# Moving layer 1's late adaptive-modulation sums into layer 0's down projection and layer 1's linear-attention projections

A Trainium2 kernel in Tile, reviewed for correctness before it was run.

## The reference

~~~python
import jax
import jax.numpy as jnp
from jax import lax
import numpy as np
D_MODEL = 1024
BATCH = 1
SEQ = 1024
DEPTH = 2
GRID_W = 64
CTX_LEN = 256
HEAD_DIM = 64
GLA_HEADS = 4
NA_HEADS = 6
SWA_HEADS = 6
SWA_KV_HEADS = 2
GLA_W = GLA_HEADS * HEAD_DIM
NA_W = NA_HEADS * HEAD_DIM
SWA_W = SWA_HEADS * HEAD_DIM
SWA_KV_W = SWA_KV_HEADS * HEAD_DIM
MIX_WIDTH = GLA_W + NA_W + SWA_W
GLA_RANK = 16
GLA_TAU = 16.0
GLA_CHUNK = 64
NA_KH = 8
NA_KW = 16
NA_QW = 16
NA_CB = NA_KW + NA_QW
SWA_WINDOW = 128
SWA_BLOCK = 128
ROPE_THETA = 10000.0
NORM_EPS = 1e-6
D_FF = -(-8 * D_MODEL // (3 * 256)) * 256
IN_SPLITS = (GLA_W, GLA_W, GLA_W, GLA_W, GLA_RANK, GLA_RANK, NA_W, NA_W, NA_W, SWA_W, SWA_KV_W, SWA_KV_W)
IN_WIDTH = sum(IN_SPLITS)
kernel_name = 'hybrid_parallel_head_groups_dit'
def rms_norm(x, g):
    xf = x.astype(jnp.float32)
    y = xf * lax.rsqrt(jnp.mean(xf * xf, axis=-1, keepdims=True) + NORM_EPS)
    return (y * g.astype(jnp.float32)).astype(x.dtype)
def split_cols(p):
    bounds = [int(b) for b in np.cumsum(IN_SPLITS)[:-1]]
    return jnp.split(p, bounds, axis=-1)
def split_heads(a, n_heads):
    return a.reshape(a.shape[:-1] + (n_heads, HEAD_DIM))
def axial_rope(n_tokens):
    t = jnp.arange(n_tokens, dtype=jnp.int32)
    row = (t // GRID_W).astype(jnp.float32)
    col = (t % GRID_W).astype(jnp.float32)
    n_freq = HEAD_DIM // 4
    inv_freq = ROPE_THETA ** (-jnp.arange(n_freq, dtype=jnp.float32) / n_freq)
    ang = jnp.concatenate([row[:, None] * inv_freq, col[:, None] * inv_freq], axis=-1)
    return jnp.cos(ang), jnp.sin(ang)
def apply_rope(a, cos, sin):
    half = HEAD_DIM // 2
    af = a.astype(jnp.float32)
    a1, a2 = af[..., :half], af[..., half:]
    cs = cos[None, :, None, :]
    sn = sin[None, :, None, :]
    return jnp.concatenate([a1 * cs - a2 * sn, a1 * sn + a2 * cs], axis=-1).astype(a.dtype)
def gla_heads(a):
    B, T, _ = a.shape
    return a.reshape(B, T, GLA_HEADS, HEAD_DIM).transpose(0, 2, 1, 3)
def gla_log_decay(z_low, w2, b2):
    z = (z_low @ w2 + b2).astype(jnp.float32)
    return gla_heads(jax.nn.log_sigmoid(z) / GLA_TAU)
def gla_chunked(q, k, v, log_a, s0):
    B, H, T, dk = q.shape
    dv = v.shape[-1]
    n = T // GLA_CHUNK
    def chunks(a):
        return a.astype(jnp.float32).reshape(B, H, n, GLA_CHUNK, a.shape[-1])
    qc, kc, vc, la = chunks(q), chunks(k), chunks(v), chunks(log_a)
    b = jnp.cumsum(la, axis=3)
    b_last = b[:, :, :, -1:, :]
    q_in = qc * jnp.exp(b)
    k_in = kc * jnp.exp(-b)
    k_end = kc * jnp.exp(b_last - b)
    lower = jnp.tril(jnp.ones((GLA_CHUNK, GLA_CHUNK), dtype=bool))
    a_intra = jnp.where(lower, jnp.einsum('bhncd,bhnsd->bhncs', q_in, k_in), 0.0)
    o_intra = jnp.einsum('bhncs,bhnse->bhnce', a_intra, vc)
    chunk_state = jnp.einsum('bhnsd,bhnse->bhnde', k_end, vc)
    chunk_decay = jnp.exp(b_last[:, :, :, 0, :])
    def step(state, inp):
        dec, cs = inp
        return dec[..., None] * state + cs, state
    s_final, s_enter = lax.scan(step, s0, (jnp.moveaxis(chunk_decay, 2, 0), jnp.moveaxis(chunk_state, 2, 0)))
    o_inter = jnp.einsum('bhncd,nbhde->bhnce', q_in, s_enter)
    o = (o_intra + o_inter).reshape(B, H, T, dv).astype(v.dtype)
    return o, s_final
def gla_final_state(k, v, log_a):
    A = jnp.cumsum(log_a.astype(jnp.float32), axis=2)
    w = jnp.exp(A[:, :, -1:, :] - A)
    return jnp.einsum('bhtd,bhte->bhde', k.astype(jnp.float32) * w, v.astype(jnp.float32))
def gla_output(o, g, norm_g):
    B, H, T, dv = o.shape
    o = rms_norm(o.transpose(0, 2, 1, 3), norm_g.reshape(H, dv))
    return o.reshape(B, T, H * dv) * jax.nn.silu(g)
def gla_mixer(parts, parts_c, wa2_f, ba_f, wa2_b, ba_b, norm_g, need_ctx_out):
    q, k, v, g, za_f, za_b = parts
    qc, kc, vc, gc, zac_f, zac_b = parts_c
    scale = HEAD_DIM ** -0.5
    def flip(a):
        return jnp.flip(a, axis=2)
    K_c, V_c = gla_heads(kc), gla_heads(vc)
    la_cf = gla_log_decay(zac_f, wa2_f, ba_f)
    la_cb = gla_log_decay(zac_b, wa2_b, ba_b)
    if need_ctx_out:
        Q_c = gla_heads(qc) * scale
        zeros = jnp.zeros(K_c.shape[:2] + (HEAD_DIM, HEAD_DIM), jnp.float32)
        oc_f, s_f = gla_chunked(Q_c, K_c, V_c, la_cf, zeros)
        oc_b, s_b = gla_chunked(flip(Q_c), flip(K_c), flip(V_c), flip(la_cb), zeros)
        yc = gla_output(oc_f + flip(oc_b), gc, norm_g)
    else:
        s_f = gla_final_state(K_c, V_c, la_cf)
        s_b = gla_final_state(flip(K_c), flip(V_c), flip(la_cb))
        yc = None
    Q, K, V = gla_heads(q) * scale, gla_heads(k), gla_heads(v)
    o_f, _ = gla_chunked(Q, K, V, gla_log_decay(za_f, wa2_f, ba_f), s_f)
    o_b, _ = gla_chunked(flip(Q), flip(K), flip(V), flip(gla_log_decay(za_b, wa2_b, ba_b)), s_b)
    y = gla_output(o_f + flip(o_b), g, norm_g)
    return y, yc
def context_attention(qc, kc, vc, sink):
    B, L, Hq, dh = qc.shape
    Hkv = kc.shape[2]
    G = Hq // Hkv
    s = jnp.einsum('bqhgd,bkhd->bhgqk', qc.reshape(B, L, Hkv, G, dh), kc).astype(jnp.float32) * dh ** -0.5
    if sink is None:
        p = jax.nn.softmax(s, axis=-1)
    else:
        s_sink = jnp.broadcast_to(sink.astype(jnp.float32).reshape(1, Hkv, G, 1, 1), s.shape[:-1] + (1,))
        p = jax.nn.softmax(jnp.concatenate([s, s_sink], axis=-1), axis=-1)[..., :-1]
    o = jnp.einsum('bhgqk,bkhd->bqhgd', p.astype(vc.dtype), vc)
    return o.reshape(B, L, Hq * dh)
def neighborhood_attention(q, k, v, kc, vc, rpb):
    B, T, H, dh = q.shape
    rows = T // GRID_W
    kh = min(NA_KH, rows)
    ncb = GRID_W // NA_QW
    r = np.arange(rows)
    row_idx = np.clip(r - kh // 2, 0, rows - kh)[:, None] + np.arange(kh)[None, :]
    q_cols = np.arange(GRID_W).reshape(ncb, NA_QW)
    win_start = np.clip(q_cols - NA_KW // 2, 0, GRID_W - NA_KW)
    col_idx = np.clip(np.arange(ncb) * NA_QW - NA_KW // 2, 0, GRID_W - NA_CB)[:, None] + np.arange(NA_CB)[None, :]
    key_col = col_idx[:, None, :]
    valid = (key_col >= win_start[:, :, None]) & (key_col < win_start[:, :, None] + NA_KW)
    dr = row_idx - r[:, None] + NA_KH - 1
    dc = np.clip(key_col - q_cols[:, :, None] + NA_KW - 1, 0, 2 * NA_KW - 2)
    bias = rpb.astype(jnp.float32)[:, dr[:, None, None, :, None], dc[None, :, :, None, :]]
    bias = jnp.where(valid[None, None, :, :, None, :], bias, -jnp.inf)
    q_blk = q.reshape(B, rows, ncb, NA_QW, H, dh)
    k_grid = k.reshape(B, rows, GRID_W, H, dh)
    v_grid = v.reshape(B, rows, GRID_W, H, dh)
    ri = row_idx[:, None, :, None]
    ci = col_idx[None, :, None, :]
    k_blk = k_grid[:, ri, ci]
    v_blk = v_grid[:, ri, ci]
    scale = dh ** -0.5
    s_loc = jnp.einsum('brnqhd,brnkchd->bhrnqkc', q_blk, k_blk).astype(jnp.float32) * scale + bias
    n_loc = kh * NA_CB
    s_loc = s_loc.reshape(s_loc.shape[:5] + (n_loc,))
    s_ctx = jnp.einsum('brnqhd,blhd->bhrnql', q_blk, kc).astype(jnp.float32) * scale
    p = jax.nn.softmax(jnp.concatenate([s_loc, s_ctx], axis=-1), axis=-1)
    p_loc = p[..., :n_loc].reshape(p.shape[:5] + (kh, NA_CB)).astype(v.dtype)
    p_ctx = p[..., n_loc:].astype(vc.dtype)
    o = (jnp.einsum('bhrnqkc,brnkchd->brnqhd', p_loc, v_blk)
         + jnp.einsum('bhrnql,blhd->brnqhd', p_ctx, vc))
    return o.reshape(B, T, H * dh)
def sliding_window_attention(q, k, v, kc, vc, sink):
    B, T, Hq, dh = q.shape
    Hkv = k.shape[2]
    G = Hq // Hkv
    bs = SWA_BLOCK
    nb = T // bs
    qb = q.reshape(B, nb, bs, Hkv, G, dh)
    pad = ((0, 0), (bs, bs), (0, 0), (0, 0))
    kp, vp = jnp.pad(k, pad), jnp.pad(v, pad)
    idx = np.arange(nb)[:, None] * bs + np.arange(3 * bs)[None, :]
    kb, vb = kp[:, idx], vp[:, idx]
    kpos = idx - bs
    qpos = np.arange(T).reshape(nb, bs)
    valid = ((np.abs(qpos[:, :, None] - kpos[:, None, :]) <= SWA_WINDOW)
             & (kpos[:, None, :] >= 0) & (kpos[:, None, :] < T))
    scale = dh ** -0.5
    s_loc = jnp.einsum('bnqhgd,bnkhd->bhgnqk', qb, kb).astype(jnp.float32) * scale
    s_loc = jnp.where(valid, s_loc, -jnp.inf)
    s_ctx = jnp.einsum('bnqhgd,blhd->bhgnql', qb, kc).astype(jnp.float32) * scale
    s_sink = jnp.broadcast_to(sink.astype(jnp.float32).reshape(1, Hkv, G, 1, 1, 1), s_loc.shape[:-1] + (1,))
    p = jax.nn.softmax(jnp.concatenate([s_loc, s_ctx, s_sink], axis=-1), axis=-1)
    n_loc = 3 * bs
    L = kc.shape[1]
    p_loc = p[..., :n_loc].astype(v.dtype)
    p_ctx = p[..., n_loc:n_loc + L].astype(vc.dtype)
    o = (jnp.einsum('bhgnqk,bnkhd->bnqhgd', p_loc, vb)
         + jnp.einsum('bhgnql,blhd->bnqhgd', p_ctx, vc))
    return o.reshape(B, T, Hq * dh)
def token_mixers(h, hc, w_in, w_out, wa2_f, ba_f, wa2_b, ba_b, gla_norm, na_rpb, swa_sink, cos, sin, need_ctx_out):
    p = split_cols(h @ w_in)
    pc = split_cols(hc @ w_in)
    y_gla, yc_gla = gla_mixer(p[0:6], pc[0:6], wa2_f, ba_f, wa2_b, ba_b, gla_norm, need_ctx_out)
    nq, nk, nv = (split_heads(a, NA_HEADS) for a in p[6:9])
    nkc, nvc = split_heads(pc[7], NA_HEADS), split_heads(pc[8], NA_HEADS)
    y_na = neighborhood_attention(nq, nk, nv, nkc, nvc, na_rpb)
    sq = apply_rope(split_heads(p[9], SWA_HEADS), cos, sin)
    sk = apply_rope(split_heads(p[10], SWA_KV_HEADS), cos, sin)
    sv = split_heads(p[11], SWA_KV_HEADS)
    skc, svc = split_heads(pc[10], SWA_KV_HEADS), split_heads(pc[11], SWA_KV_HEADS)
    y_swa = sliding_window_attention(sq, sk, sv, skc, svc, swa_sink)
    y = jnp.concatenate([y_gla, y_na, y_swa], axis=-1) @ w_out
    if not need_ctx_out:
        return y, None
    yc_na = context_attention(split_heads(pc[6], NA_HEADS), nkc, nvc, None)
    yc_swa = context_attention(split_heads(pc[9], SWA_HEADS), skc, svc, swa_sink)
    yc = jnp.concatenate([yc_gla, yc_na, yc_swa], axis=-1) @ w_out
    return y, yc
def swiglu(h, w_gate, w_up, w_down):
    return (jax.nn.silu(h @ w_gate) * (h @ w_up)) @ w_down
def setup_inputs(seed: int = 0) -> dict:
    key = jax.random.key(seed)
    ks = jax.random.split(key, 24)
    f32 = jnp.float32
    D = D_MODEL
    def nrm(k, shape, s):
        return jax.random.normal(k, shape, f32) * s
    return {
        'x': nrm(ks[0], (BATCH, SEQ, D), 1.0),
        'c': nrm(ks[1], (BATCH, D), 1.0),
        'ctx': nrm(ks[2], (BATCH, CTX_LEN, D), 1.0),
        'c_ctx': nrm(ks[3], (D,), 1.0),
        'w_mod': nrm(ks[4], (DEPTH, D, 6 * D), 0.5 * D ** -0.5),
        'b_mod': nrm(ks[5], (DEPTH, 6 * D), 0.02),
        'norm_mix': 1.0 + nrm(ks[6], (DEPTH, D), 0.05),
        'norm_ffn': 1.0 + nrm(ks[7], (DEPTH, D), 0.05),
        'w_in': nrm(ks[8], (DEPTH, D, IN_WIDTH), D ** -0.5),
        'gla_wa2_f': nrm(ks[9], (DEPTH, GLA_RANK, GLA_W), GLA_RANK ** -0.5),
        'gla_ba_f': nrm(ks[10], (DEPTH, GLA_W), 0.5),
        'gla_wa2_b': nrm(ks[11], (DEPTH, GLA_RANK, GLA_W), GLA_RANK ** -0.5),
        'gla_ba_b': nrm(ks[12], (DEPTH, GLA_W), 0.5),
        'gla_norm': 1.0 + nrm(ks[13], (DEPTH, GLA_W), 0.05),
        'na_rpb': nrm(ks[14], (DEPTH, NA_HEADS, 2 * NA_KH - 1, 2 * NA_KW - 1), 0.1),
        'swa_sink': nrm(ks[15], (DEPTH, SWA_HEADS), 0.5),
        'w_out': nrm(ks[16], (DEPTH, MIX_WIDTH, D), MIX_WIDTH ** -0.5),
        'w_gate': nrm(ks[17], (DEPTH, D, D_FF), D ** -0.5),
        'w_up': nrm(ks[18], (DEPTH, D, D_FF), D ** -0.5),
        'w_down': nrm(ks[19], (DEPTH, D_FF, D), D_FF ** -0.5),
        'final_norm': 1.0 + nrm(ks[20], (D,), 0.05),
    }
def reference(x, c, ctx, c_ctx, w_mod, b_mod, norm_mix, norm_ffn, w_in, gla_wa2_f, gla_ba_f, gla_wa2_b, gla_ba_b,
              gla_norm, na_rpb, swa_sink, w_out, w_gate, w_up, w_down, final_norm):
    T = x.shape[1]
    cos, sin = axial_rope(T)
    s_lat = jax.nn.silu(c)
    s_ctx = jax.nn.silu(c_ctx)
    xc = ctx
    for i in range(DEPTH):
        need_ctx_out = i < DEPTH - 1
        mod = (s_lat @ w_mod[i] + b_mod[i])[:, None, :]
        mod_c = s_ctx @ w_mod[i] + b_mod[i]
        sh1, sc1, g1, sh2, sc2, g2 = jnp.split(mod, 6, axis=-1)
        sh1c, sc1c, g1c, sh2c, sc2c, g2c = jnp.split(mod_c, 6, axis=-1)
        h = rms_norm(x, norm_mix[i]) * (1.0 + sc1) + sh1
        hc = rms_norm(xc, norm_mix[i]) * (1.0 + sc1c) + sh1c
        y, yc = token_mixers(h, hc, w_in[i], w_out[i], gla_wa2_f[i], gla_ba_f[i], gla_wa2_b[i], gla_ba_b[i],
                             gla_norm[i], na_rpb[i], swa_sink[i], cos, sin, need_ctx_out)
        x = x + g1 * y
        h = rms_norm(x, norm_ffn[i]) * (1.0 + sc2) + sh2
        x = x + g2 * swiglu(h, w_gate[i], w_up[i], w_down[i])
        if need_ctx_out:
            xc = xc + g1c * yc
            hc = rms_norm(xc, norm_ffn[i]) * (1.0 + sc2c) + sh2c
            xc = xc + g2c * swiglu(hc, w_gate[i], w_up[i], w_down[i])
    return rms_norm(x, final_norm)
_drawn_inputs = setup_inputs
def setup_inputs(seed=0):
    import zlib
    import numpy as np
    out = dict(_drawn_inputs(seed))
    spreads = {}
    factors = {'norm_mix': 3.772,
     'gla_wa2_f': 3.36,
     'gla_wa2_b': 3.295,
     'gla_norm': 7.884,
     'na_rpb': 8.0,
     'swa_sink': 8.0,
     'norm_ffn': 6.167}
    for name, (base, spread) in spreads.items():
        noise = np.random.default_rng([zlib.crc32(name.encode()), seed]).standard_normal(out[name].shape)
        drawn = base * np.exp(spread * noise) if base else spread * noise
        out[name] = jnp.asarray(drawn.astype(out[name].dtype))
    for name, factor in factors.items():
        out[name] = (out[name] * factor).astype(out[name].dtype)
    return out
~~~

## The kernel before

This version passed the check below.

Parts that the change does not touch are left out, as marked.

~~~python
import math
from contextlib import ExitStack
import numpy as np
import concourse.bass as bass
import concourse.tile as tile
from concourse import mybir
from concourse.masks import make_identity
from concourse._compat import with_exitstack
F32 = mybir.dt.float32
F32R = mybir.dt.float32r
I32 = mybir.dt.int32
AF = mybir.ActivationFunctionType
ALU = mybir.AluOpType
AX = mybir.AxisListType
PSUM = bass.MemoryType.PSUM
DRAM = bass.MemoryType.DRAM
D = 1024
KD = 8
T = 1024
C = 256
N = T + C
DEPTH = 2
FF = 2816
NF = FF // 128
EPS = 1e-6
BIG = 1e30
B0, B1, BC = (0, 512), (512, 512), (1024, 256)
KR = (4, 16)
RP_H, RP_W = 23, 63
# ... lines 30 to 76 left out
def hybrid_layers(ctx: ExitStack, tc: tile.TileContext, A, K, out):
    nc = tc.nc
    V, S, G, PE, SY = nc.vector, nc.scalar, nc.gpsimd, nc.tensor, nc.sync
    cst = ctx.enter_context(tc.tile_pool(name="cst", bufs=1))
    big = ctx.enter_context(tc.tile_pool(name="big", bufs=1))
    wp = ctx.enter_context(tc.tile_pool(name="wp", bufs=1))
    wk = ctx.enter_context(tc.tile_pool(name="wk", bufs=1))
    sm = ctx.enter_context(tc.tile_pool(name="sm", bufs=8))
    ps = ctx.enter_context(tc.tile_pool(name="ps", bufs=1, space=PSUM))
    dr = ctx.enter_context(tc.tile_pool(name="dr", bufs=1, space=DRAM))
# ... lines 87 to 90 left out
    def t_h(s, dt=F32R):
        return big.tile([128, N], dt, tag="h", name=nm(s), bufs=16)
    def t_s(s, dt=F32):
        return big.tile([128, N], dt, tag="s5", name=nm(s), bufs=9)
    def t_w2(s, shape=(128, 512), dt=F32):
        return wk.tile(list(shape), dt, tag="w2", name=nm(s), bufs=6)
    def t_ev(s):
        return wk.tile([128, 512], F32, tag="ev", name=nm(s), bufs=3)
    def t_rt(s):
        return wk.tile([128, 112], F32, tag="rt", name=nm(s), bufs=2)
    def t_p(s):
        return wk.tile([128, 640], F32, tag="p5", name=nm(s), bufs=4)
    def p_a(s):
        return ps.tile([128, 512], F32, tag="pa", name=nm(s), bufs=2)
    def p_b(s):
        return ps.tile([128, 512], F32, tag="pb", name=nm(s), bufs=3)
    def p_c(s):
        return ps.tile([128, 512], F32, tag="pc", name=nm(s), bufs=3)
# ... lines 109 to 112 left out
    def small(s, w=1):
        return sm.tile([128, w], F32, tag=f"s{w}", name=nm(s), bufs=7)
    ident = cst.tile([128, 128], F32, name="ident")
    make_identity(nc, ident)
    ones = cst.tile([128, 1], F32, name="ones")
    G.memset(ones, 1.0)
    mhalf = cst.tile([128, 1], F32, name="mhalf")
# ... lines 120 to 132 left out
    pv = cst.tile([128, 64], F32, name="pv")
    bmT = cst.tile([128, 96], F32, name="bmT")
# ... lines 135 to 137 left out
    sT = cst.tile([128, KD, 32], F32, name="sT")
# ... lines 139 to 142 left out
    swam = cst.tile([128, 384], F32, name="swam")
    bones = cst.tile([128, 2], F32, name="bones")
    tri = cst.tile([128, 2, 128], F32, name="tri")
    zsel = cst.tile([112, 2], F32, name="zsel")
# ... lines 147 to 151 left out
    modT = [cst.tile([128, 2, 48], F32, name=f"modT{l}") for l in range(DEPTH)]
    av = [cst.tile([128, 2, 2, 8], F32, name=f"av{l}") for l in range(DEPTH)]
    fq = cst.tile([128, 40], F32, name="fq")
    wz = [None] * DEPTH
    nsink = [cst.tile([128, 6], F32, name=f"nsink{l}") for l in range(DEPTH)]
    qsc = cst.tile([128, 1], F32, name="qsc")
    G.memset(qsc[0:64], -0.125)
    G.memset(qsc[64:128], 1.0)
    xD = [dr.tile([128, KD, N], F32, name=f"xD{l}") for l in range(DEPTH)]
    xmD = [dr.tile([128, N], F32, name=f"xmD{k}") for k in range(KD)]
    aD = [dr.tile([128, N], F32, name=f"aD{f}") for f in range(NF)]
    yD = [[dr.tile([D, n], F32, name=f"yD{l}_{o}") for (o, n) in (B0, B1, BC)] for l in range(DEPTH)]
    vswD = [dr.tile([N, 128], F32, name=f"vswD{l}") for l in range(DEPTH)]
    vcD = [dr.tile([C, 384], F32, name=f"vcD{l}") for l in range(DEPTH)]
    vD = [dr.tile([T, 384], F32, name=f"vD{l}") for l in range(DEPTH)]
    naD = [[dr.tile([2, 128, N], F32, name=f"naD{l}_{i}") for i in range(6)] for l in range(DEPTH)]
    swD = [[dr.tile([2, 128, N], F32, name=f"swD{l}_{i}") for i in range(4)] for l in range(DEPTH)]
    sgD = [[dr.tile([128, N], F32, name=f"sgD{l}_{i}") for i in range(2)] for l in range(DEPTH)]
    laD = [[dr.tile([128, N], F32, name=f"laD{l}_{i}") for i in range(4)] for l in range(DEPTH)]
    rpD = [dr.tile([6, RP_H, RP_W], F32, name=f"rpD{l}") for l in range(DEPTH)]
    def t_raw(name, shape, dt=F32):
        return wp.tile(shape, dt, tag="wr", name=nm(name), bufs=2)
    def run(gen):
        for _ in gen:
            pass
    def merge(a, b, na, nb, drain=True):
        live = [True, True]
        while live[0] or (drain and live[1]):
            for i, (g, n) in enumerate(((a, na), (b, nb))):
                for _ in range(n):
                    if live[i]:
# ... lines 183 to 187 left out
                        yield r
    def seq(*gens):
        for g in gens:
            yield from g
    def split(raw, name, shape, engine=V):
        h = wp.tile(shape, F32R, tag="wx", name=nm(name + "h"), bufs=8)
        S.activation(h, raw, AF.Copy)
        l = wp.tile(shape, F32R, tag="wx", name=nm(name + "l"), bufs=8)
# ... lines 196 to 246 left out
    def modulation(l, u0, u1, alloc, bank):
# ... lines 248 to 257 left out
        for u in range(u0, u1):
            mac = wk.tile([128, 128], F32, tag="mac", name=nm("mac"), bufs=1)
# ... lines 260 to 350 left out
    def prep(l):
# ... lines 352 to 362 left out
        wz[l] = cst.tile([112, 4, 128], F32R, tag="wz", name=nm("wz"))
# ... lines 364 to 381 left out
        SY.dma_start(rpD[l][:, 4:19, 16:47], rv.rearrange("h (a b) -> h a b", b=31))
    def gla(l, hh, hl, ctx_out, before, given):
        w_in = A["w_in"][l]
        vt = [t_s("gv"), t_s("gv")]
# ... lines 386 to 417 left out
        for o, n in blks:
            tp = p_b("zt")
            for j in range(n // 128):
                t = o // 128 + j
                pt = either(p_a, p_c, "gvp")
                proj_tok(ws, hh, hl, t, pt, 0, 288)
                with tc.high_priority(600):
# ... lines 425 to 437 left out
            for i in range(4):
# ... lines 439 to 445 left out
                if o == 1024 and i == 0:
                    with tc.issue_after(silu[-1].ins):
                        silu.append(S.preload_act_table_set("natural_log_exp_and_others"))
                with tc.issue_after(silu[-1].ins):
                    S.activation(la[:, :n], la[:, :n], AF.Exp, scale=-1.0)
# ... lines 451 to 454 left out
        def chain():
            state = [[None, None], [None, None]]
            for d, blk, visit in ((0, BC, 0), (1, BC, 1), (0, B0, 0), (1, B1, 0), (0, B1, 1), (1, B0, 1)):
                for p in range(2):
                    state[p][d] = yield from gla_block(l, p, d, blk, visit, qT[p], kT[p], oT[p], vtile,
                                                       state[p][d], ctx_out or blk is not BC)
        def finish():
            fb = blks if ctx_out else blks[1:]
# ... lines 463 to 491 left out
    def gla_block(l, p, d, blk, visit, qT, kT, oT, vtile, st_in, full):
# ... lines 493 to 499 left out
        bv = bp[:, :n].rearrange("p (a b) -> p a b", b=64)
        last = 63 if d == 0 else 0
        dec = small("dec", 8)
        S.activation(dec[:, :nch], bv[:, :, last], AF.Exp, scale=1.0 / 16)
        if full:
            qi, ki = t_w2("qi"), t_w2("ki")
# ... lines 506 to 509 left out
        bl = small("bl", 8)
        V.tensor_copy(bl[:, :nch], bv[:, :, last])
        ke = t_w2("ke")
        V.tensor_tensor(ke[:, :n].rearrange("p (a b) -> p a b", b=64),
# ... lines 514 to 534 left out
        sx = wk.tile([128, 7, 64], F32, tag="sx", name=nm("sx"), bufs=2)
        st_out = wk.tile([128, 64], F32, tag="gst", name=nm("gst"), bufs=6)
        enter, cur = {}, st_in
        for i, c in enumerate(order):
            nxt = st_out if i == nch - 1 else sx[:, i, :]
            enter[c] = cur
            if cur is None:
                V.tensor_copy(nxt, csv(c))
            else:
# ... lines 544 to 561 left out
        for c in range(nch):
            if enter[c] is not None:
                for h in range(2):
                    r = slice(64 * h, 64 * h + 64)
# ... lines 566 to 587 left out
    def store_parts(dst, src, o, n, scale, grid=False):
        hi, lo = t_ev("hi"), t_ev("lo")
        hr, lr = hi.bitcast(F32R), lo.bitcast(F32R)
        if grid:
# ... lines 592 to 602 left out
    def swa_proj(l, hh, hl, ctx_out):
        w_in = A["w_in"][l]
        for g in range(2):
            ws = wtok(w_in, ((2208 + 192 * g, 192), (2592 + 64 * g, 64), (2720 + 64 * g, 64)), (2, 3) if g == 0 else ())
            for o, n in (BC, B0, B1):
                sts = []
                for j in range(n // 128):
                    t = o // 128 + j
                    pt = p_a("swp")
                    c0 = 0
                    if o == 1024 and not ctx_out:
# ... lines 614 to 616 left out
                    with tc.high_priority(600):
                        tm = t_ev("swtm")
                        S.activation(tm[:, 256:320], pt[:, 256:320], AF.Copy)
                        SY.dma_start(vswD[l][t * 128:(t + 1) * 128, 64 * g:64 * g + 64], tm[:, 256:320])
# ... lines 621 to 631 left out
                        else:
                            if c0:
                                G.memset(st[:, 128:192], 0.0)
                            V.tensor_copy(st[:, c0:256], pt[:, c0:256])
                    sts.append(st)
                    yield
                for i in range(1 if o == 1024 and not ctx_out else 0, 2):
                    tt = p_a("tab")
                    for j, st in enumerate(sts):
                        PE.transpose(tt[:, j * 128:(j + 1) * 128], st[:, 128 * i:128 * i + 128], ident)
                    with tc.high_priority(600):
                        store_parts(swD[l][2 * g + i], tt, o, n, qsc if i else -0.125)
    def nv_proj(l, hh, hl):
        w_in = A["w_in"][l]
        ws = wtok(w_in, ((1824, 384),), (3,))
        for t in range(10):
            pt = p_a("nvp")
            proj_tok(ws, hh, hl, t, pt, 0, 384)
            ev = t_ev("nvev")
            S.activation(ev[:, :384], pt[:, :384], AF.Copy)
            dst = vD[l][t * 128:(t + 1) * 128, :] if t < 8 else vcD[l][(t - 8) * 128:(t - 7) * 128, :]
            SY.dma_start(dst, ev[:, :384])
            yield
    def nqk_proj(l, hh, hl, ctx_out):
        w_in = A["w_in"][l]
        for p in range(3):
            for qk in range(2):
                w = wcols(w_in, 1056 + 384 * qk + 128 * p)
                for blk in (BC, B0, B1):
                    o, n = blk
                    if blk is BC and qk == 0 and not ctx_out:
                        continue
                    pt = p_a("nqk")
                    proj_T(w, hh, hl, blk, pt)
                    store_parts(naD[l][2 * p + qk], pt, o, n, 1.0 if qk else -0.125, qk == 0 and blk is not BC)
                    yield
    def make_q(src, r0, nn, alloc):
# ... lines 669 to 681 left out
    def softmax_pair(nl, emit_loc, emit_ctx, bias, nsk, m, sums):
        sc = p_c("sc")
        pr = [t_p("P") if nsk is not None else wp.tile([128, 640], F32, tag="wx", name=nm("P"), bufs=8)
# ... lines 685 to 688 left out
        for i in range(2 if nl else 0):
            sl.append(p_c("sl"))
            emit_loc(i, sl[i][:, 0:nl])
        for i in range(2):
            V.tensor_scalar(pr[i][:, nl:nl + 256], sc[:, i * 256:(i + 1) * 256], 1.0,
                            BIG if nsk is None else nsk[:, i:i + 1], ALU.mult, ALU.min, accum_out=m[:, i:i + 1])
            if nl:
                V.tensor_tensor_reduce(out=pr[i][:, 0:nl], in0=sl[i][:, 0:nl], in1=bias(i), scale=1.0,
                                       scalar=m[:, i:i + 1], op0=ALU.add, op1=ALU.min, accum_out=m[:, i:i + 1])
        for i in range(2):
            P = pr[i][:, 0:nl + 256]
# ... lines 700 to 707 left out
    def turn_pair(pr, nck, banks):
        res = []
        for g, c in enumerate(range(0, nck, 2)):
# ... lines 711 to 719 left out
            else:
                V.tensor_copy(pT[:, :w * 256], tp[:, :w * 256])
            res.append(pT)
        return res
    def pv_pair(pT, nck, vfun, op):
        for c in range(nck):
            for i in range(2):
                o = ((c % 2) * 2 + i) * 128
                line[:] = [PE.matmul(op[64 * i:64 * i + 64], vfun(i, c), pT[c // 2][:, o:o + 128],
                                     start=(c == 0), stop=(c == nck - 1), tile_position=(0, 64 * i))]
    def denominators(mins, sums, nt, nsk=None, grid=False):
        bc = t_w2("bc")
        n = 128 * nt
        rr = small("rr", 8)
        if nsk is not None:
            e = small("e", 8)
            V.tensor_tensor(e[:, :2 * nt].rearrange("p (j h) -> p j h", h=2),
# ... lines 737 to 760 left out
    def pipeline(tiles):
        late = []
        def step(scores=None):
            if scores is None or len(late) == 2:
                turns, values = late.pop(0)
                behind(turns)
# ... lines 767 to 771 left out
        for scores, turns, values in tiles:
            step(scores)
            late.append((turns, values))
            yield
        while late:
            step()
    def swa_mix(l, ctx_out):
# ... lines 779 to 782 left out
        def tile(pair, qs, nsk, b, i, jt, nt, box):
# ... lines 784 to 789 left out
            def scores():
                if jt == 0:
                    box["m"], box["sums"] = small("m", 8), small("sums", 8)
                box[jt] = softmax_pair(
                    nl,
                    lambda a, dst: qk(dst, qs[a], ks[pair[a][0]], qsl, lambda x: x[:, lo * 128:hi * 128]),
                    lambda a, dst: qk(dst, qs[a], ks[pair[a][0]], qsl, lambda x: x[:, T:N]),
                    lambda a: swam[:, m0:m0 + nl], nsk,
                    box["m"][:, 2 * jt:2 * jt + 2], box["sums"][:, 2 * jt:2 * jt + 2])
            def vf(a, c):
# ... lines 800 to 827 left out
    CS = (0, 8, 24, 32)
    PAT = (0, 1, 1, 2)
    PCOL = (16, 8, 0)
    def na_mix(l, ctx_out):
# ... lines 832 to 834 left out
        def tile(p, qs, ks, half, n, nt, gms, vw, box):
# ... lines 836 to 841 left out
            def scores():
                if n == 0:
                    box["m"], box["sums"] = small("m", 8), small("sums", 8)
                box[n] = softmax_pair(
                    0 if ctx_tile else 384,
                    lambda j, dst: qk(dst, qs[j], ks[j], qsl, ksl),
                    lambda j, dst: qk(dst, qs[j], ks[j], qsl, lambda x: x[:, T:N]),
                    lambda j: gms[j][:, PAT[n] * 384:(PAT[n] + 1) * 384],
                    None, box["m"][:, 2 * n:2 * n + 2], box["sums"][:, 2 * n:2 * n + 2])
            def vf(a, c):
                if c < 3 and not ctx_tile:
# ... lines 853 to 856 left out
            def turns():
                box[n] = turn_pair(box[n], 2 if ctx_tile else 5, (p_a, p_a, p_b))
                if n == nt - 1:
                    box["ys"] = denominators(box["m"], box["sums"], nt, grid=not ctx_tile)
# ... lines 861 to 869 left out
        def tiles():
            for p in range(3):
# ... lines 872 to 879 left out
                if ctx_out:
                    box = {}
                    for n in range(2):
                        yield tile(p, qs, ks, 2, n, 2, None, vw, box)
                gts = []
                for i in range(2):
                    gt = t_raw("gt", [128, 16, 48])
                    h = 2 * p + i
                    t = rpD[l]
                    for r in range(8):
                        src = bass.AP(tensor=t.tensor, offset=t.offset + h * RP_H * RP_W + r * RP_W,
                                      ap=[[1, 16], [RP_W, 16], [1, 48]])
                        SY.dma_start(gt[16 * r:16 * r + 16], src)
                    gts.append(gt)
                for half in range(2):
                    gms = []
                    for i in range(2):
# ... lines 897 to 899 left out
                        for pi in range(3):
                            v = gm[:, pi * 384:(pi + 1) * 384].rearrange("p (a b) -> p a b", b=32)
                            G.tensor_tensor(v, v, rev(gts[i], (15 - a0) * 48 + 47 - PCOL[pi], [[-48, 12], [-1, 32]]),
                                            ALU.add)
                        gms.append(gm)
                    box = {}
                    for n in range(4):
                        yield tile(p, qs, ks, half, n, 4, gms, vw, box)
        return pipeline(tiles())
    def out_proj(l, blks):
# ... lines 910 to 917 left out
        def part(grp):
# ... lines 919 to 924 left out
            for m in range(KD):
                w = wcols(A["w_out"][l], 128 * m)
                for o, n in grp:
                    pt = either(p_a, p_c, "op")
                    proj_T(w, yh, yl, (o, n), pt)
                    v = 1 if o == 1024 else 0
# ... lines 931 to 934 left out
                yield
        run(part(blks[:-1]))
        def norms():
            for blk in blks[:-1]:
# ... lines 939 to 941 left out
                for k in range(KD):
                    xv = x[k][:, blk[0]:blk[0] + blk[1]]
                    if blk == BC:
                        modulate(l, 1, xv, r[:, :C], k, yh, yl, blk, False)
                    else:
                        scaled(l, xv, r, k, yh, yl, blk)
                    yield
        run(merge(part(blks[-1:]), norms(), 1, 2))
        return x, yh, yl, block_rstd(ss, blks[-1])
    def scaled(l, xv, rs, k, hh, hl, blk):
# ... lines 952 to 958 left out
    def t_x(s, dt=F32R):
        return wp.tile([128, 2, 512], dt, tag="wx", name=nm(s), bufs=8)
# ... lines 961 to 963 left out
    def token_sums(l, x, yh, yl, rs, ops, ctx_too):
# ... lines 965 to 969 left out
        db = sm.tile([128, 4], F32, tag="db", name=nm("db"), bufs=1)
# ... lines 971 to 976 left out
        def low(v, b, dst):
            V.scalar_tensor_tensor(dst[1], v, b, dst[0].bitcast(F32), ALU.add, ALU.subtract)
        last = None
        for k in range(4):
            scale(k)
            v11, v12 = half(x[k], 0), half(x[k], 1)
            V.tensor_tensor(v11, v12, v11, ALU.subtract)
        for k in range(4):
            ops["t1"][k] = [half(yh[k], 1), half(yl[k], 1)]
            S.activation(ops["t1"][k][0], half(x[k], 0), AF.Copy)
            last = V.tensor_tensor(ops["t1"][k][1], half(x[k], 0), ops["t1"][k][0].bitcast(F32), ALU.subtract)
        yield
        b2 = [modT[l][:, 0, 28 + k:29 + k] for k in range(4)]
        for k in range(4):
            with tc.issue_after(last.ins):
                scale(k + 4)
            v12, v22 = half(x[k], 1), half(x[k + 4], 1)
# ... lines 994 to 1021 left out
    def gates_seven(l, x, yh, yl, rs, ctx_too):
        order = ("b11", "b21", "t1", "t3", "t2", "b22", "t4")
        jobs = [(f, w) for f in range(0, NF, 2) for w in ("w_gate", "w_up")]
        early = 3 if ctx_too else 4
        ops = {w: [None] * 4 for w in order}
        for k in range(4):
            ops["b11"][k] = [yh[k][:, 0:512], yl[k][:, 0:512]]
            ops["b21"][k] = [yh[k + 4][:, 0:512], yl[k + 4][:, 0:512]]
        def load(f, name, i):
            t = t_raw("wr", [128, KD, 128])
            c0 = 128 * (f + i)
            SY.dma_start(t, A[name][l][:, c0:c0 + 128].rearrange("(k p) f -> p k f", p=128))
# ... lines 1034 to 1063 left out
        feed = weights()
        ready = [next(feed) for _ in range(3)]
        def take():
            w = ready.pop(0)
            new = next(feed, None)
            if new is not None:
                ready.append(new)
            return [[t.rearrange("p (k f) -> p k f", f=128)[:, k] for t in w] for k in range(4)]
        def product(i, bank, start):
# ... lines 1073 to 1086 left out
        def context_done(j, i, bank):
            f = jobs[j][0] + i
            if j % 2 == 0:
                c = wk.tile([128, 7, 64], F32, tag="sx", name=nm("gc"), bufs=2)
                gates[j, "c", i] = c = c.rearrange("p a b -> p (a b)")[:, 0:C]
                S.activation(c, bank[:, 0:C], AF.Silu)
                return
            c = t_ev("uc")[:, 0:C]
            V.tensor_tensor(c, gates.pop((j - 1, "c", i)), bank[:, 0:C], ALU.mult)
            SY.dma_start(aD[f][:, T:N], c)
        gates = {}
        def result(j, i):
            c = t_ev("us") if j % 2 else t_p("gs")[:, 0:512]
            gates[j, i] = c
            return c
# ... lines 1102 to 1126 left out
        for j in range(2):
            held[j] = first_products(j, p_a("q1"), p_b("q2"))
            first_sum(j, *held[j])
            if j == 0:
                next(sums)
        held[2] = first_products(2, p_c("q1"), p_b("q2"))
        next(sums)
        if early == 4:
            held[3] = first_products(3, p_b("q1"), p_b("q2"))
        run(sums)
        for j in range(len(jobs)):
            if j < early:
                pa, pb = held.pop(j)
            else:
                pa, pb = first_products(j, p_a("q1"), p_b("q2"))
            if j not in (0, 1):
                first_sum(j, pa, pb)
# ... lines 1144 to 1168 left out
    def modulation_behind(l, u0, u1, row, sums, wide, ahead, every):
        nu, nv = u1 - u0, 2 if u0 == 0 else 1
        part = wk.tile([128, 128], F32, tag="mac", name=nm("mpart"), bufs=1)
        pv4 = part[:, 0:16 * nu * nv].rearrange("p (v b) -> p v b", v=nv)
        todo = [(u, k) for u in range(u0, u1) for k in range(KD)]
        def rows():
            for u, k in todo:
                r = row("wm")[:, 0:512]
                G.dma_start(r, A["w_mod"][l, 128 * k:128 * k + 128, 512 * u:512 * u + 512])
                yield r
        feed, ready, acc = rows(), [], None
        for u, k in todo:
            while len(ready) < ahead:
                r = next(feed, None)
                if r is None:
                    break
                ready.append(r)
            r = ready.pop(0)
            if k == 0:
                acc = sums()
            for v in range(nv):
                if k == 0:
                    V.tensor_scalar(acc[v], r, sT[:, k, v:v + 1], None, ALU.mult)
                else:
                    V.scalar_tensor_tensor(acc[v], r, sT[:, k, v:v + 1], acc[v], ALU.mult, ALU.add)
# ... lines 1194 to 1215 left out
            V.scalar_tensor_tensor(av[l][:, w, v], modT[l][:, v, 24 * w + 8:24 * w + 16], 1.0,
                                   pv[:, 16 + 16 * w + 8 * l:24 + 16 * w + 8 * l], ALU.add, ALU.mult)
        yield
    def down_next(l):
        def sums(m, hs, n, pt):
            for f0 in range(0, NF, KD):
                nf = min(KD, NF - f0)
                r = t_raw("wr", [128, KD, 128])
                SY.dma_start(r[:, 0:nf], A["w_down"][l][128 * f0:128 * (f0 + nf), 128 * m:128 * m + 128]
                             .rearrange("(k p) f -> p k f", p=128))
                w = split(r[:, 0:nf], "wd", [128, nf, 128])
                for f in range(f0, f0 + nf):
                    for q, (i, b) in enumerate(((0, 0), (0, 1), (1, 0))):
                        PE.matmul(pt[:, 0:n], w[i][:, f - f0, :], hs[f][b], start=(f == 0 and q == 0),
                                  stop=(f == NF - 1 and q == 2))
        def take(f, o, n, dst):
            r = t_w2("ar")[:, 0:n]
            G.dma_start(r, aD[f][:, o:o + n])
            halve(dst, r)
            return dst
        def block(blk, hs, xs, aside, steps):
            o, n = blk
            v = 1 if blk == BC else 0
            ss = t_w2("ss")[:, 0:n]
            for m in range(KD):
                SY.dma_start(xs[m], xmD[m][:, o:o + n])
            for m in range(KD):
                pt = either(p_a, p_b, "pd")
                sums(m, hs, n, pt)
                V.scalar_tensor_tensor(xs[m], pt[:, 0:n], modT[l][:, v, 40 + m:41 + m], xs[m], ALU.mult, ALU.add)
                if blk != BC:
                    S.dma_start(xD[l + 1][:, m, o:o + n], xs[m])
                if m == 0:
                    S.activation(ss, xs[m], AF.Square)
                else:
                    sq = t_ev("sq")[:, 0:n]
                    S.activation(sq, xs[m], AF.Square)
                    V.tensor_tensor(ss, ss, sq, ALU.add)
                if m in steps:
                    for _ in range(steps[m]):
                        next(aside, None)
            return token_rstd(ss, n)
        def sums_of():
            t = t_x("macc", F32)
            return [t[:, 0], t[:, 1]]
        aside = modulation_behind(l + 1, 0, 4, t_w2, sums_of, t_ev, 3, 2)
        rqs = []
        for o in (0, 512):
            hs = []
            for f in range(NF):
                t = (t_h if f < 16 else t_s)("ha", F32R)
                hs.append(take(f, o, 512, [t[:, 0:512], t[:, 512:1024]]))
            xs = []
            for i in range(3):
                t = t_s("xm")
                xs += [t[:, 0:512], t[:, 512:1024]]
            xs += [t_p("xm")[:, 0:512] for _ in range(2)]
            rqs.append(block((o, 512), hs, xs, aside, {m: 2 for m in range(1, 6)}))
        run(aside)
        hs, t = [], None
        for f in range(NF):
            if f % 2 == 0:
                t = t_x("hc").rearrange("p a b -> p (a b)") if f < 8 else t_s("hc", F32R)
            o = 512 * (f % 2)
            hs.append(take(f, T, C, [t[:, o:o + C], t[:, o + C:o + 2 * C]]))
        hh, hl = [t_h("hh") for _ in range(KD)], [t_h("hl") for _ in range(KD)]
        def norms():
            for rq, (o, n) in zip(rqs, (B0, B1)):
                rs = across(rq, n)
                for k in range(KD):
                    xv = t_w2("xn")
                    G.dma_start(xv, xD[l + 1][:, k, o:o + n])
                    modulate(l + 1, 0, xv, rs, k, hh, hl, (o, n), False)
                    if k % 2:
                        yield
        xs = []
        for i in range(4):
            t = t_p("xm")
            xs += [t[:, 0:C], t[:, C:2 * C]]
        rq = block(BC, hs, xs, norms(), {m: 1 for m in range(KD)})
        def last():
            rs = across(rq, C)
            for k in range(KD):
                modulate(l + 1, 0, xs[k], rs[:, 0:C], k, hh, hl, BC, False)
        return hh, hl, last
    def down_blocks(l, gain):
        def hidden(o):
            for f in range(NF):
                t = (t_h if f < 16 else t_s)("ha", F32R)
                r = t_w2("ar")
                G.dma_start(r, aD[f][:, o:o + 512])
                hs.append([t[:, 0:512], t[:, 512:1024]])
                halve(hs[f], r)
        def sums(m, pts):
            for f0 in range(0, NF, KD):
                nf = min(KD, NF - f0)
                r = t_raw("wr", [128, KD, 128])
                SY.dma_start(r[:, 0:nf], A["w_down"][l][128 * f0:128 * (f0 + nf), 128 * m:128 * m + 128]
                             .rearrange("(k p) f -> p k f", p=128))
                w = split(r[:, 0:nf], "wd", [128, nf, 128])
                if len(pts) == 1:
                    product(pts[0], w, f0, nf)
                else:
                    kept.append((w, f0, nf))
        def product(span, w, f0, nf):
            pt, c0, n = span
            for f in range(f0, f0 + nf):
                for q, (i, b) in enumerate(((0, 0), (0, 1), (1, 0))):
                    PE.matmul(pt[:, 0:n], w[i][:, f - f0, :], hs[f][b][:, c0:c0 + n],
                              start=(f == 0 and q == 0), stop=(f == NF - 1 and q == 2))
        def rows(o):
            res = []
            for m in range(KD):
                if m >= 4:
                    xm = t_p("xm")[:, 0:512]
                elif m % 2 == 0:
                    t = t_s("xm")
                    xm = t[:, 0:512]
                else:
                    xm = t[:, 512:1024]
                SY.dma_start(xm, xmD[m][:, o:o + 512])
                res.append(xm)
            return res
        def add(x, m, span):
            pt, c0, n = span
            V.scalar_tensor_tensor(x[m][:, c0:c0 + n], pt[:, 0:n], modT[l][:, 0, 40 + m:41 + m],
                                   x[m][:, c0:c0 + n], ALU.mult, ALU.add)
        hs, kept = [], []
        hidden(0)
        x0 = rows(0)
        for m in range(KD):
            span = (either(p_a, p_b, "pd"), 0, 512)
            sums(m, [span])
            add(x0, m, span)
        hs.clear()
        hidden(512)
        spans = []
        for m in range(2):
            spans.append((p_a("pd"), 0, 512))
            sums(m, spans[m:])
            for j in range(2):
# ... lines 1357 to 1361 left out
        for m in range(2, KD - 1):
            span = (p_a("pd"), 0, 512)
            sums(m, [span])
            add(x1, m, span)
            if m == 4:
                tops = [final_top(x1, 128 * j, (p_c if j < 3 else p_b)("ft")) for j in range(4)]
        spans = [(p_a("pd"), 256 * i, 256) for i in range(2)]
        sums(KD - 1, spans)
        for i in range(2):
# ... lines 1371 to 1375 left out
    def final_half(x, t0, i, tp, sq):
        for k in range(4):
            PE.transpose(tp[:, k * 128:(k + 1) * 128], x[4 * i + k][:, t0:t0 + 128], ident)
        S.activation(t_ev("fj"), tp, AF.Square, accum_out=sq[:, i:i + 1])
    def final_top(x, t0, tp):
        sq = small("fs", 8)
        final_half(x, t0, 0, tp, sq)
        return tp, sq
    def final_rest(x, gain, t0, base, top, tp):
# ... lines 1385 to 1389 left out
        fo = wp.tile([128, D], F32, tag="wx", name=nm("fo"), bufs=8)
# ... lines 1391 to 1397 left out
    def first_load(blk):
# ... lines 1399 to 1402 left out
        for j in range(nt):
            r = t_s("xr")[:, :D]
            t0 = o + j * 128
            src = A["x"][0, t0:t0 + 128, :] if o < T else A["ctx"][0, t0 - T:t0 - T + 128, :]
            SY.dma_start(r, src)
            S.activation(t_w2("junk", (128, D), mybir.dt.bfloat16), r, AF.Square, accum_out=sq[:, j:j + 1])
            raws.append(r)
        inverse_root(sq[:, :nt], sq[:, :nt], 1.0 / D, nt)
        return raws, across(sq, n)
    def first_turn(blk, raws, k, dst):
        n = blk[1]
        tp = p_b("xt")
        for j in range(n // 128):
            PE.transpose(tp[:, j * 128:(j + 1) * 128], raws[j][:, k * 128:(k + 1) * 128], ident)
        S.activation(dst, tp[:, :n], AF.Copy)
        SY.dma_start(xD[0][:, k, blk[0]:blk[0] + n], dst)
        return tp[:, :n]
    ctx_raws, ctx_rs = first_load(BC)
    ctx_x = [t_s("xc") for _ in range(2)]
    def ctx_part(k):
        return ctx_x[k // 4][:, (k % 4) * C:(k % 4 + 1) * C]
    for k in range(KD):
        first_turn(BC, ctx_raws, k, ctx_part(k))
    modulation_first(0)
    for l in range(DEPTH):
        ctx_out = l < DEPTH - 1
        blks = (BC, B0, B1) if ctx_out else (B0, B1)
        if l == 0:
            hh, hl = [t_h("hh") for _ in range(KD)], [t_h("hl") for _ in range(KD)]
            def first_context():
                for k in range(KD):
                    modulate(0, 0, ctx_part(k), ctx_rs[:, :C], k, hh, hl, BC, k % 2 == 1)
            held = {}
            def first_fetch(blk):
                held[blk] = first_load(blk)
            def first_norm(blk):
                raws, rs = held[blk]
                for k in range(KD):
                    xt = first_turn(blk, raws, k, t_p("xe")[:, :blk[1]])
                    modulate(0, 0, xt, rs[:, :blk[1]], k, hh, hl, blk, False)
            given = [wcols(A["w_in"][0], c0, e) for c0, e in ((256, G), (0, G))]
            first_context()
            first_fetch(B0)
            before = {(B0[0], 0): [lambda: first_norm(B0)], (B0[0], 1): [lambda: first_fetch(B1)],
                      (B1[0], 0): [lambda: first_norm(B1)], (B1[0], 1): [load_constants, lambda: prep(0)]}
        else:
            given = ()
            before = {(BC[0], 0): [last_norm], (BC[0], 1): [lambda: prep(1)]}
        chain, finish = gla(l, hh, hl, ctx_out, before, given)
        if l == 0:
            rest = modulation(l, 4, 12, lambda: t_raw("wm", [128, 1024]), p_a)
        else:
            rest = modulation_behind(l, 4, 12, t_w2, lambda: [t_ev("macc")], t_ev, 1, 2)
        proj = seq(swa_proj(l, hh, hl, ctx_out), nv_proj(l, hh, hl), nqk_proj(l, hh, hl, ctx_out))
        proj = merge(proj, rest, 2, 1)
        run(merge(chain(), proj, 1, 1, False))
        run(merge(seq(finish(), swa_mix(l, ctx_out)), proj, 1, 1))
        run(na_mix(l, ctx_out))
        x, hh, hl, rs = out_proj(l, blks)
        gates_seven(l, x, hh, hl, rs, ctx_out)
        if ctx_out:
            hh, hl, last_norm = down_next(l)
        else:
            gain = t_s("gain")[:, 0:D]
            SY.dma_start(gain, A["final_norm"].rearrange("(o d) -> o d", o=1).broadcast_to([128, D]))
            down_blocks(l, gain)
_INS = ['x', 'c', 'ctx', 'c_ctx', 'w_mod', 'b_mod', 'norm_mix', 'norm_ffn', 'w_in', 'gla_wa2_f', 'gla_ba_f',
        'gla_wa2_b', 'gla_ba_b', 'gla_norm', 'na_rpb', 'swa_sink', 'w_out', 'w_gate', 'w_up', 'w_down', 'final_norm']
_OUTS = [((1, 1024, 1024), 'float32')]
def kernel(**inputs):
    import numpy as _np
    import concourse.bacc as _bacc
    import concourse.tile as _tile
    from concourse import mybir as _mybir
    from concourse.bass_utils import run_bass_kernel_spmd as _run
    nc = _bacc.Bacc("TRN2", target_bir_lowering=False, num_devices=1)
    arrays, ins, consts = {}, {}, {}
    for name in _INS:
        a = _np.ascontiguousarray(inputs[name])
        arrays[f"in_{name}_dram"] = a
        ins[name] = nc.dram_tensor(f"in_{name}_dram", a.shape, _mybir.dt.from_np(a.dtype), kind="ExternalInput").ap()
    for name, a in host_constants().items():
        arrays[f"in_const_{name}_dram"] = a
        consts[name] = nc.dram_tensor(f"in_const_{name}_dram", a.shape, _mybir.dt.from_np(a.dtype),
                                      kind="ExternalInput").ap()
    outs = []
    for i, (shape, dtype) in enumerate(_OUTS):
        dt = _mybir.dt.from_np(_np.dtype(dtype))
        outs.append(nc.dram_tensor(f"out_{i}_dram", shape, dt, kind="ExternalOutput").ap())
    with _tile.TileContext(nc, schedule_with_timeline_sim=True) as tc:
        hybrid_layers(tc, ins, consts, outs[0])
    r = _run(nc, [arrays], core_ids=[0])
    got = tuple(r.results[0][f"out_{i}_dram"] for i in range(len(_OUTS)))
    return got[0]
~~~

## The change

Layer 1's modulation units 4 to 12 used to run beside its own chain and projections. The change starts them earlier: `down_next` builds a generator `rest` and queues it behind units 0 to 4 through `seq`, and the two large down blocks take three steps at each of six output groups. `rest` is then returned, and hooks between layer 1's GLA projections advance it two steps at a time, with `run(rest)` at the last context hook. Vector work and weight loads are thereby spread over phases that have room for them.

~~~diff
--- before.py
+++ after.py
@@ -1257,9 +1257,10 @@
             return token_rstd(ss, n)
         def sums_of():
             t = t_x("macc", F32)
             return [t[:, 0], t[:, 1]]
-        aside = modulation_behind(l + 1, 0, 4, t_w2, sums_of, t_ev, 3, 2)
+        rest = modulation_behind(l + 1, 4, 12, t_w2, lambda: [t_ev("macc")], t_ev, 2, 2)
+        aside = seq(modulation_behind(l + 1, 0, 4, t_w2, sums_of, t_ev, 3, 2), rest)
         rqs = []
         for o in (0, 512):
             hs = []
             for f in range(NF):
@@ -1269,10 +1270,9 @@
             for i in range(3):
                 t = t_s("xm")
                 xs += [t[:, 0:512], t[:, 512:1024]]
             xs += [t_p("xm")[:, 0:512] for _ in range(2)]
-            rqs.append(block((o, 512), hs, xs, aside, {m: 2 for m in range(1, 6)}))
-        run(aside)
+            rqs.append(block((o, 512), hs, xs, aside, {m: 3 for m in range(1, 7)}))
         hs, t = [], None
         for f in range(NF):
             if f % 2 == 0:
                 t = t_x("hc").rearrange("p a b -> p (a b)") if f < 8 else t_s("hc", F32R)
@@ -1296,9 +1296,9 @@
         def last():
             rs = across(rq, C)
             for k in range(KD):
                 modulate(l + 1, 0, xs[k], rs[:, 0:C], k, hh, hl, BC, False)
-        return hh, hl, last
+        return hh, hl, last, rest
     def down_blocks(l, gain):
         def hidden(o):
             for f in range(NF):
                 t = (t_h if f < 16 else t_s)("ha", F32R)
@@ -1446,23 +1446,26 @@
             before = {(B0[0], 0): [lambda: first_norm(B0)], (B0[0], 1): [lambda: first_fetch(B1)],
                       (B1[0], 0): [lambda: first_norm(B1)], (B1[0], 1): [load_constants, lambda: prep(0)]}
         else:
             given = ()
-            before = {(BC[0], 0): [last_norm], (BC[0], 1): [lambda: prep(1)]}
+            def more(n):
+                for _ in range(n):
+                    next(rest, None)
+            before = {(b[0], i): [lambda: more(2)] for b in (B0, B1, BC) for i in range(4)}
+            before[BC[0], 0] = [last_norm]
+            before[BC[0], 1] = [lambda: prep(1)]
+            before[BC[0], 3] = [lambda: run(rest)]
         chain, finish = gla(l, hh, hl, ctx_out, before, given)
-        if l == 0:
-            rest = modulation(l, 4, 12, lambda: t_raw("wm", [128, 1024]), p_a)
-        else:
-            rest = modulation_behind(l, 4, 12, t_w2, lambda: [t_ev("macc")], t_ev, 1, 2)
+        rest = modulation(l, 4, 12, lambda: t_raw("wm", [128, 1024]), p_a) if l == 0 else iter(())
         proj = seq(swa_proj(l, hh, hl, ctx_out), nv_proj(l, hh, hl), nqk_proj(l, hh, hl, ctx_out))
         proj = merge(proj, rest, 2, 1)
         run(merge(chain(), proj, 1, 1, False))
         run(merge(seq(finish(), swa_mix(l, ctx_out)), proj, 1, 1))
         run(na_mix(l, ctx_out))
         x, hh, hl, rs = out_proj(l, blks)
         gates_seven(l, x, hh, hl, rs, ctx_out)
         if ctx_out:
-            hh, hl, last_norm = down_next(l)
+            hh, hl, last_norm, rest = down_next(l)
         else:
             gain = t_s("gain")[:, 0:D]
             SY.dma_start(gain, A["final_norm"].rearrange("(o d) -> o d", o=1).broadcast_to([128, D]))
             down_blocks(l, gain)
~~~

## The check

The check is the build for the chip, then a run in the instruction-level simulator with its race detector on. The run must end, and the outputs must be finite and agree with the reference within bounds. The ways it can end:

A. it passes
B. a data race: two accesses to the same memory (SBUF, PSUM or DRAM) that nothing orders, a PSUM bank conflict among them
C. a semaphore race: a wait that different increments can meet, or an increment or clear that is not ordered with a wait and can change what the wait sees
D. deadlock or hang: instructions wait on each other for ever, whether the build finds the cycle, the simulator stops, or the run times out
E. NaN or inf turns up in an output or on the way
F. wrong values: finite, but they differ from the reference by more than the check allows
G. a read of memory that was never written or still holds another tile's data, or an access out of bounds
H. the build refuses the kernel: no space, an operand or instruction that the hardware rules do not allow, or a check of the builder such as low-precision accumulation
I. the chip stops the program with an error

## The review, before the run

**Step counts.** `modulation_behind(l + 1, 0, 4, ...)` walks 4 × 8 = 32 rows. With `every` = 2 that is about 16 yields plus the final one, so about 17. The two blocks issue 2 × 6 × 3 = 36 steps. Units 0 to 4 therefore finish before `norms()` needs `av[1]` and `modT[1]`, even if every row yielded. Dropping `run(aside)` is safe for that half.

About 19 steps reach `rest`, which has 64 rows and about 33 yields. `down_next` thus returns with `rest` suspended part way, having been advanced only through `aside`.

**Generator lifetime, the least trusted place.** `seq` is `for g in gens: yield from g`. At return, `aside` is a `seq` generator suspended inside `yield from rest`. It is a plain local of `down_next`. `last` captures `rq`, `xs`, `hh` and `hl`, `norms` does not name it, and `block` received it only as an argument.

When the frame dies, `aside` loses its last reference and Python closes it. Closing a generator that is suspended in `yield from` also closes the inner generator. That holds even though `return hh, hl, last, rest` keeps a reference to `rest`. The caller receives a closed generator.

After that, `next(rest, None)` in `more` returns None at every call, and `run(rest)` at `before[BC[0], 3]` loops zero times. No Python error is raised. The fallback is gone too, because layer 1 now sets `rest` to `iter(())`.

**Consequence.** The `av` write for units 4 to 12 stands after the row loop and is never traced. At most five of the eight units have been summed, so the later modulation columns cannot be complete. `modT[1]` holds units 0 to 4, which are columns 0 to 15. The gate g1 and the FFN shift, scale and gate lie above them. `av[1][:, 1]` is unwritten as well.

Both are `cst` tiles that other units or entries did write, so they have slots and the build has no obvious reason to object. Layer 1's `out_proj` needs g1, `scaled` and `token_sums` need the FFN entries, and `down_blocks` reads `modT[l][:, 0, 40 + m:41 + m]`. The simulator's fill for unwritten SBUF is NaN, and it enters the residual stream as a per-partition scalar. Every output row would be hit.

**Late binding.** `more` and the lambda read the enclosing `rest`, which is rebound only after `gla(...)` returns. The hooks run in `gla`'s body, so the binding itself is right.

**Hook keys.** If index 3 did not exist for BC, `run(rest)` would never be called. The body is hidden, but the existing `(BC[0], 1)` hook shows that hooks fire for BC in layer 1.

**Slots.**
- `mac` has one buffer. The first generator's `part` is finished before the second's is first written.
- `ev` has three: one `macc` held across yields, one `sq`, one wide temporary. The old merge with `store_parts` already held `macc` beside `hi` and `lo`.
- `w2` has six: `ss`, at most two rows of `rest`, and one `ar` or `xn` plus a broadcast row. This fits.
- A prefetched row that is never read, and a half-built `macc`, only release their slots. No deadlock follows.

**Ordering.** All buffers are Tile tiles, so Tile derives the waits from traced accesses. No manual semaphore or PSUM flag changes.

**Numerics.** Had `rest` completed, the arithmetic and its order per unit would be unchanged.

**Between E and G.** The root is a read of constant-tile columns that were never written. Those bytes belong to no earlier tile, so the NaN fill is what should expose it, as a non-finite value on the way or in the output.

Chances: A 6%, B 1%, C 1%, D 3%, E 48%, G 36%, F 2%, H 3%, I 0%.

Forecast: E

## The result

The version read memory that it had not written, or went out of bounds.

~~~text
RuntimeError: Attempt to read data for sbuf tensor modT1_114 (id: 19) accessed memory that's uninitialized
~~~

## The repair

A later version passed the same check. Against the failing version:

~~~diff
--- before.py
+++ after.py
@@ -1253,19 +1253,20 @@
                     V.tensor_tensor(ss, ss, sq, ALU.add)
                 if m in steps:
                     for _ in range(steps[m]):
                         next(aside, None)
             return token_rstd(ss, n)
         def sums_of():
             t = t_x("macc", F32)
             return [t[:, 0], t[:, 1]]
         rest = modulation_behind(l + 1, 4, 12, t_w2, lambda: [t_ev("macc")], t_ev, 2, 2)
-        aside = seq(modulation_behind(l + 1, 0, 4, t_w2, sums_of, t_ev, 3, 2), rest)
+        first = modulation_behind(l + 1, 0, 4, t_w2, sums_of, t_ev, 3, 2)
+        aside = (None for g in (first, rest) for _ in g)
         rqs = []
         for o in (0, 512):
             hs = []
             for f in range(NF):
                 t = (t_h if f < 16 else t_s)("ha", F32R)
                 hs.append(take(f, o, 512, [t[:, 0:512], t[:, 512:1024]]))
             xs = []
             for i in range(3):
                 t = t_s("xm")
~~~

## Why

The fault is the pair `aside = seq(modulation_behind(...), rest)` and `return hh, hl, last, rest` in `down_next`. `seq` is `for g in gens: yield from g`. A Python generator that is closed while suspended in `yield from` also closes the generator it delegates to.

By the printed arguments, the first generator walks 4 × 8 = 32 rows and `rest` walks 8 × 8 = 64. The two wide blocks call `next(aside, None)` at `{m: 3 for m in range(1, 7)}`, which is 2 × 6 × 3 = 36 steps. If `every` = 2 means one yield per two rows, the first generator takes about 17 steps and about 19 go to `rest`, against about 33 that it needs. The yield lines are left out, so the counts are estimates, but `rest` is plainly not finished. At that point `aside` is suspended inside `yield from rest`.

When `down_next` returns, nothing printed keeps `aside` alive. `block` had it only as an argument, and `last` does not name it. Its last reference goes, Python closes it, and the close passes through `yield from` to `rest`. The caller therefore holds a finished generator.

In layer 1, `more(2)` calls `next(rest, None)` and gets None each time, and `lambda: run(rest)` loops zero times. No Python error appears. Layer 1's own `rest` has become `iter(())`, so nothing else does the work.

Units 4 to 12 of layer 1 cover columns 16 to 47 of `modT[1]`: g1 and all of the FFN shift, scale and gate. They are not all completed, and the closing write of `av[1]` for them is never traced. Layer 1 still reads those columns, for example `modT[l][:, 0, 28 + k:29 + k]` in `token_sums` and `modT[l][:, 0, 40 + m:41 + m]` in `down_blocks`. The tool names exactly that tile: "sbuf tensor modT1_114 (id: 19) accessed memory that's uninitialized".

The repair replaces `seq` by `aside = (None for g in (first, rest) for _ in g)`. A `for` loop over a generator does not close it when the outer generator is closed. The outer one only drops its own reference, and the returned `rest` keeps the inner one alive at its next row. The hooks then resume it and finish it. This is a cure: the missing columns are really computed, and the check's comparison of values also passed. Giving the first generator the name `first` has no effect of its own. The hooks, the step counts and `iter(())` stayed as they were and needed no repair.

Removing `run(aside)` helped to expose the trap: earlier `aside` wrapped no generator that was handed on, and it was exhausted before the return. It is not wrong in itself once `rest` survives.

The evidence does not settle which instruction made the first bad read. The g1 use in `out_proj` is likely, but its lines are left out. It also does not settle how many of units 4 to 12 had been summed, or whether any columns above 15 had been written before the close.

## On a chip

It would do harm: the instructions that finish layer 1's late modulation are never emitted, so the columns left unwritten among g1 and the FFN shift, scale and gate would come from whatever bytes SBUF held, and the output would be wrong. This rests on the code; nothing shown ran on a chip.

## The review in hindsight

The review found the cause and chose another letter. The step that decided it was "Closing a generator that is suspended in `yield from` also closes the inner generator", joined to the count of 36 steps against the roughly 50 that both generators need. It also predicted that `more` and `run(rest)` would do nothing silently, and it named `modT[1]` as the tile with missing columns.

The step that went wrong was "the NaN fill is what should expose it, as a non-finite value on the way or in the output". That assumed the simulator lets the read happen and that the NaN is noticed later. In this run the read itself was refused, with a message that the memory was uninitialized.

The review's own chain ended in a read of columns that no instruction had written, which is the wording of G. It said so under "Between E and G", calling the root "a read of constant-tile columns that were never written", and then weighed the later symptom above the first event. The question was how the check fails first, and the read comes before any NaN it could produce.

## What to carry to other kernels

When a Python generator that emits instructions is wrapped by another and also handed on, check what happens when the wrapper dies: a wrapper suspended in `yield from` closes the inner generator with it, while a plain `for` loop drops its own reference, so the inner generator survives if something else still holds it. Count the steps taken against the steps needed at each return, and treat `next(g, None)` and a draining loop as silent if `g` has been closed. When work moves between phases and the old fallback is removed, find for each column that is read later the traced write that fills it. In this simulator a missing write to a constant tile showed itself as a refused read, before any NaN in an output.
